# A change to a kernel

A Trainium2 kernel in raw Bass. Each change is traced through the code before it is run; then its result is given, and at the end why.

## The inputs

From the reference program:

~~~python
D_MODEL = 1024
BATCH = 1
SEQ = 512
DEPTH = 2
CTX_LEN = 256
GRID_W = 64
EPS = 1e-6
D_CONV = 512
CONV_WIDTH = 31
GLA_HEADS = 4
GLA_DK = 64
GLA_DV = 128
GLA_QK = GLA_HEADS * GLA_DK
GLA_V = GLA_HEADS * GLA_DV
GLA_RANK = 16
GLA_GATE_NORM = 16.0
GLA_CHUNK = 64
ATT_HEADS = 8
ATT_KV_HEADS = 2
ATT_GROUP = ATT_HEADS // ATT_KV_HEADS
ATT_HD = 64
ATT_Q = ATT_HEADS * ATT_HD
ATT_KV = ATT_KV_HEADS * ATT_HD
ATT_BLOCK = 128
ROPE_AXIS_DIM = ATT_HD // 2
ROPE_THETA = 10000.0
IN_SPLITS = (D_CONV, D_CONV, D_CONV,
             GLA_QK, GLA_QK, GLA_V, GLA_V, GLA_RANK, GLA_RANK,
             ATT_Q, ATT_KV, ATT_KV, ATT_Q,
             D_MODEL, D_MODEL, D_MODEL)
N_IN = sum(IN_SPLITS)
D_INNER = 2 * D_MODEL
D_MLSTM = D_INNER // 2
D_RET = D_INNER - D_MLSTM
N_HEADS_MLSTM = 4
N_HEADS_RET = 4
HD_M = D_MLSTM // N_HEADS_MLSTM
HD_R = D_RET // N_HEADS_RET
CONV_K = 4
CHUNK = 64
ROPE_BASE = 10000.0
D_IN_PROJ = 5 * D_MLSTM + 2 * N_HEADS_MLSTM + 4 * D_RET
def setup_inputs(seed=0):
    out = dict(first_inputs(seed))
    for name, value in second_inputs(seed + 1).items():
        if name != "x":
            out[name + "_2"] = value
    return out
def setup_inputs(seed=0):
    import zlib
    import numpy as np
    out = dict(_drawn_inputs(seed))
    spreads = {}
    factors = {'c_ctx': 2.73,
     'norm_g': 8.0,
     'b_mod': 6.256,
     'b_in': 8.0,
     'conv_dw_b': 8.0,
     'conv_ln_g': 8.0,
     'conv_ln_b': 8.0,
     'gla_b_gate': 7.698,
     'gla_norm_g': 8.0,
     'q_norm_g': 8.0,
     'k_norm_g': 8.0,
     'norm_g_2': 6.852,
     'conv_b_2': 190.577,
     'b_igate_2': 64.0,
     'gn_m_2': 60.093,
     'gn_r_2': 38.239,
     'final_g_2': 22.253}
    for name, (base, spread) in spreads.items():
        noise = np.random.default_rng([zlib.crc32(name.encode()), seed]).standard_normal(out[name].shape)
        drawn = base * np.exp(spread * noise) if base else spread * noise
        out[name] = jnp.asarray(drawn.astype(out[name].dtype))
    for name, factor in factors.items():
        out[name] = (out[name] * factor).astype(out[name].dtype)
    return out
~~~

## The kernel

This version passes the check below. Parts that the changes do not touch are left out, as marked.

~~~python
from contextlib import ExitStack
from itertools import chain
import numpy as np
import concourse.bass as bass
from concourse import mybir
F32 = mybir.dt.float32
I32 = mybir.dt.int32
ALU = mybir.AluOpType
ACT = mybir.ActivationFunctionType
AX = mybir.AxisListType
P = 128
D = 1024
KD = D // P
TC, TX = 256, 512
T = TC + TX
DEPTH = 2
EPS = 1e-6
HALF_PI = float(np.pi / 2)
C_VAL, C_GLU, C_CGATE, C_GQ, C_GK, C_GV, C_GG, C_LR, C_AQ, C_AK, C_AV, C_AG, C_M = (
    0, 512, 1024, 1536, 1792, 2048, 2560, 3072, 3104, 3616, 3744, 3872, 4384)
TAPS, PAD = 31, 15
GLA_CHUNK = 64
RANK = 16
C_MI, C_RQ = 5120, 5128
HEADS2, HD2, TAPS2 = 4, 256, 4
CH = 128
# ... lines 27 to 33 stand in the diff
    i = np.arange(P)
    c[:, K_ID:K_ID + P] = np.eye(P)
    c[:, K_HALF:K_HALF + P] = (i[:, None] // 64 == i[None] // 64) / 64.0
# ... lines 37 to 61 left out
    rope = np.stack([np.cos(ang), np.sin(ang)], 1).astype(np.float32)
    return c, m, rope
def mod_groups(l, a):
    todo = ([(0, g) for g in range(8, 12)] if l == 0 else []) + [(l + 1, g) for g in range(12)]
    n = len(todo) // 4
# ... lines 67 to 81 stand in the diff
            yield [("values", n, c)]
        yield [("turn", n, NCH - 1)]
# ... lines 84 to 95 left out
class Counts:
    def __init__(self, nc, ctx, known):
        self.nc, self.ctx, self.known, self.at, self.sems = nc, ctx, known, {}, {}
    def sem(self, name):
        if name not in self.sems:
            self.sems[name] = self.ctx.enter_context(self.nc.semaphore(name))
        return self.sems[name]
    def mark(self, key, name, count):
        assert key not in self.at, key
        self.at[key] = (name, count)
    def reached(self, key):
        if self.known is None:
            return self.sem("draft"), 1
        name, count = self.known[key]
        return self.sem(name), count
class Lane:
    def __init__(self, counts, eng, who):
        self.m, self.eng, self.who, self.name, self.n = counts, eng, who, None, {}
    def stage(self, name):
        self.name = f"{self.who}_{name}"
        self.n.setdefault(self.name, 0)
    def tell(self, key=None):
        self.n[self.name] += 1
        if key is not None:
            self.m.mark(key, self.name, self.n[self.name])
        return self.m.sem(self.name), 1
    def link(self, ins, key=None):
        ins.then_inc(*self.tell(key))
        self.eng.wait_ge(self.m.sem(self.name), self.n[self.name])
def write_program(nc, I, out, known):
    with ExitStack() as ctx:
        def sb(name, shape, dt=F32):
            return ctx.enter_context(nc.sbuf_tensor(name, shape, dt))
        m = Counts(nc, ctx, known)
        at = m.reached
        const = sb("const", [P, K_END])
        xT = sb("xT", [P, KD, T])
        hT = sb("hT", [P, KD, T])
        RING, SLOT = 4, 2048
        wring = sb("wring", [P, RING, SLOT])
        NSET = 7
        FIRST_SETS, LATER_SETS = [6, 0], [1, 2, 3, 4, 5]
        cols = sb("cols", [P, NSET, P])
        cT = sb("cT", [P, 24])
        modT = sb("modT", [P, 2, 24, 2])
        posi = sb("posi", [P, TX], I32)
        gsT = sb("gsT", [P, KD, 2])
        rstd = sb("rstd", [P, T])
        rope = sb("rope", [P, 2, TX])
# ... lines 145 to 147 left out
        arena = sb("arena", [P, A0 + A1 + A2])
        def cut(at, *shape):
            n = int(np.prod(shape))
            v = arena[:, at:at + n]
            if len(shape) == 2:
                v = v.rearrange("p (a b) -> p a b", b=shape[1])
            elif len(shape) == 3:
                v = v.rearrange("p (a b c) -> p a b c", b=shape[1], c=shape[2])
            return v, at + n
        res, _ = cut(0, 12, T)
# ... lines 158 to 174 left out
        gscan = sb("gscan", [P, T])
# ... lines 176 to 184 left out
        UO = {"c": 0, "x": TC + 2 * PAD}
        cg, _ = cut(A0 + A1, 4, T)
# ... lines 187 to 190 left out
        md, o = cut(A0 + 20 * T, 2, 512)
        assert o <= A0 + A1 + A2, o
        md_first, _ = cut(A0 + 15 * T, 2, 512)
        xin, _ = cut(A0, 6, D)
# ... lines 195 to 206 stand in the diff
        NM, o = cut(o, 260)
        HN, o = cut(o, 256)
        KW, o = cut(o, 256)
        C2, o = cut(o, 2, 260)
        UBs, o = cut(o, TX)
        rI, o = cut(o, TX)
        rF, o = cut(o, TX)
        rM, o = cut(o, TX)
# ... lines 215 to 228 stand in the diff
        ones = const[:, K_ONE:K_ONE + P]
        block = ctx.enter_context(nc.Block())
# ... lines 231 to 236 stand in the diff
        def set1(l):
            return [(I["norm_g"][l], 0, 8), (I["b_mod"][l], 8, 24),
# ... lines 239 to 253 left out
        def col(s, r):
            return cols[:, s, r:r + 1]
        @block.tensor
        def _(eng):
# ... lines 258 to 260 left out
            def claim(*banks):
                for b in banks:
                    if b in last_on:
                        eng.wait_ge(*at(("free", last_on.pop(b))))
            def next_bank(ring, key):
                turn_of[ring] += 1
                b = rings[0][ring][turn_of[ring] % len(rings[0][ring])]
                if b in last_on:
                    eng.wait_ge(*at(("free", last_on[b])))
# ... lines 270 to 272 left out
            def job(ring, key, mms):
                mms(bank[next_bank(ring, key)]).then_inc(*pe.tell(("full", key)))
            def weights(view, K, C, parts=None):
                n = len(plan)
                slot = wring[:, n % RING, 0:K * C].rearrange("p (k c) -> p k c", c=C)
# ... lines 278 to 281 left out
            def used(key):
                plan[-1][1] = key
            def wv(t, c0, C):
                return t[:, c0:c0 + C].rearrange("(k p) c -> p k c", p=P)
            def acc(parts):
                def mms(out):
                    for i, (o_, a, b_) in enumerate(parts):
                        last = eng.matmul(o_(out), a, b_, start=(i == 0), stop=(i == len(parts) - 1))
                    return last
                return mms
            def project(key, w, c, src, K, sg, ring="A", M=P):
                t0, n = SEG[sg]
                job(ring, key, acc([(lambda o_: o_[0:M, 0:n], w[:, k, c:c + M], src[:, k, t0:t0 + n])
                                    for k in range(K)]))
# ... lines 296 to 333 left out
            eng.wait_ge(*at("first rows in"))
# ... lines 335 to 357 left out
            def mod_finish(L, g):
                ncol = 2 if L < 2 else 1
                eng.wait_ge(*at(("mod summed", L, g)))
                i = mod_no[0] % 2
                mod_no[0] += 1
# ... lines 363 to 369 stand in the diff
            mod_no = [0]
            def square_sum(L, k):
                for i, sg in enumerate(["x", "c"] if L < 2 else ["x"]):
                    t0, n = SEG[sg]
                    eng.wait_ge(*at(("squares", L, sg, k)))
                    mm = eng.matmul(bank[4 + i][:, 0:n], ones, hT[:, k, t0:t0 + n], start=(k == 0), stop=(k == KD - 1))
                    mm.then_inc(*pe.tell(("ss", L, sg, k)))
            def gla_core(l, p, d, between, rate):
# ... lines 378 to 392 left out
                if d == 0 and (l, p) != (0, 0):
                    eng.wait_ge(*at(("gla out read", l if p else l - 1, 1 - p)))
# ... lines 395 to 403 left out
                for ui, u in enumerate(order):
# ... lines 405 to 408 left out
                    if outs:
                        eng.wait_ge(*at(("att masked", key, u)))
                        eng.wait_ge(*at(("gla v", l)))
                        for hh in range(2):
                            h = 2 * p + hh
                            c1 = col0 + (hh * 256 if sg == "c" else 0)
                            first = d == 0 and ((sg == "x" and u == 2) or (sg == "c" and u == 0 and hh == 0))
                            last = eng.matmul(accs[sg][hh][:, c1:c1 + P], gv[:, u, h * P:(h + 1) * P],
                                              AM[:, ui % 2, hh * P:(hh + 1) * P], start=first, stop=False,
                                              skip_group_check=True)
# ... lines 419 to 689 left out
            for l in range(DEPTH):
# ... lines 691 to 699 left out
                def gate_cols():
# ... lines 701 to 706 left out
                    eng.wait_ge(*at(("gate rows", l)))
                    job("A", ("gcols", l), mms)
                    def mms2(o_):
                        for h in range(4):
                            last = eng.matmul(o_[:, h * NCH:(h + 1) * NCH], const[0:4, K_SEL + h * P:K_SEL + (h + 1) * P],
                                              rI[0:4, P - 1:TX:P], start=True, stop=True)
                        return last
# ... lines 714 to 719 stand in the diff
                    q, v = qk2[b], vv[b]
                    if kind == "mod load":
                        if l < DEPTH - 1:
# ... lines 723 to 726 left out
                    elif kind == "out":
# ... lines 728 to 733 left out
                        eng.wait_ge(*at(("ys", l, 6)))
                        for k in range(14):
                            eng.matmul(bank[7 - j][:, 0:TX], w_out[j][:, k, :], ys[:, k, :], start=(k == 0), stop=False)
                    elif kind == "gates":
# ... lines 738 to 754 stand in the diff
                                                                     rU[0:4, :], start=True, stop=True))
                    else:
                        c = x[0]
                        k = (l, n, c)
                        ts = slice(c * P, (c + 1) * P)
                        W = HD2 if r else HD2 + 1
                        if kind == "scores":
                            eng.wait_ge(*at(("qk ready", l, n)))
                            job("V", ("s2", k), acc([(lambda o_: o_[:, 0:P], q[:, 2 + j, ts], q[:, j, ts]) for j in range(2)]))
                            if c < NCH - 1:
                                def mms(o_):
                                    for j in range(2):
                                        last = eng.transpose(o_[:, j * P:(j + 1) * P], q[:, 2 + j, ts], ident)
                                    return last
                                eng.wait_ge(*at(("qk ready", l, n)))
# ... lines 770 to 776 stand in the diff
                                job("V", ("inter", k), acc([(lambda o_: o_[:, 0:W], q[:, j, ts], C2[:, j, 0:W])
                                                            for j in range(2)]))
# ... lines 779 to 785 stand in the diff
                            def mms3(o_):
                                for j in range(2):
# ... lines 788 to 792 left out
                for j in range(OUT_EARLY):
                    key = ("y", L, j, "x")
                    eng.wait_ge(*at(("ys", l, 7)))
                    for k in range(14, 16):
                        mm = eng.matmul(bank[7 - j][:, 0:TX], w_out[j][:, k, :], ys[:, k, :], start=False, stop=(k == 15))
                    mm.then_inc(*pe.tell(("full", key)))
# ... lines 799 to 814 left out
            for u in range(4):
                for half in range(2):
# ... lines 817 to 821 left out
                    eng.wait_ge(*at(("h ready", 4, "x", KD - 1)))
                    job("A", ("final", u, half), mms)
        @block.scalar
        def _(eng):
            act = Lane(m, eng, "act")
            act.stage("start")
            def fn(out_, in_, func, key=None, **kw):
# ... lines 829 to 835 stand in the diff
                    evac(("xT", k, g), xT[:, k, t0:t0 + n], 0, n)
            evac(("cols", 6), cols[:, 6, :], 0, P)
            fn(cT[:, :], cols[:, 6, 8:32], ACT.Silu, ("cT",))
# ... lines 839 to 860 left out
            def tiles(name, l, dst, ntile, seg, func=ACT.Identity, b0=None, off=None, first=0):
                for j in range(first, first + ntile):
                    for sg in seg:
                        t0, n = SEG[sg]
                        t1 = off[sg] + PAD if off else t0
                        kw = {"bias": col(l, b0 + j)} if b0 is not None else {}
# ... lines 867 to 948 left out
            for l in range(DEPTH):
# ... lines 950 to 1059 left out
                for a in range(4):
                    mods = mod_groups(l, a)
# ... lines 1062 to 1078 left out
                            modulate(mods[2 + b_][0], [mods[2 + b_][1]])
                            act.stage("merge")
            act.stage("rotary")
# ... lines 1082 to 1088 stand in the diff
                head_of_layer(L)
                act.stage("cell_gates")
# ... lines 1091 to 1097 left out
                def silu(n, j):
                    eng.wait_ge(*at(("conv2", l, n, j)))
                    q = qk2[n % 2]
                    last = j == 3
                    cb = col(s, 96 + (8 if j >= 2 else 0) + 2 * (n % 4) + j % 2)
                    fn(q[:, j, :], q[:, j, :], ACT.Silu, ("qk ready", l, n) if last else None, bias=cb)
                for kind, n, *x in steps2():
# ... lines 1105 to 1109 left out
                    elif kind == "gates":
                        evac(("gcols", l), qcol[:, :, :, :], 0, 64)
                        fn(qcol[:, :, 0, :], qcol[:, :, 0, :], ACT.Exp)
# ... lines 1113 to 1144 stand in the diff
                    elif kind == "scores":
                        c = x[0]
                        k = (l, n, c)
                        if c < NCH - 1:
# ... lines 1149 to 1151 left out
                            elif n:
                                eng.wait_ge(*at(("full", ("dC", (l, n - 1, NCH - 2), 1))))
                            if not r:
                                eng.wait_ge(*at(("gate cols scaled", l)))
                            evac(("kT", k), KW, 0, HD2, ACT.Copy, scale=scale)
                            m.mark(("kw", k), *m.at[("free", ("kT", k))])
                    elif kind == "values":
                        c = x[0]
                        k = (l, n, c)
                        if c or n:
                            eng.wait_ge(*at(("hn", (l, n, c - 1) if c else (l, n - 1, NCH - 1))))
# ... lines 1163 to 1172 left out
        def _(eng):
            dve = Lane(m, eng, "dve")
            dve.stage("start")
            tt = lambda o_, a, b, op, key=None: dve.link(eng.tensor_tensor(o_, a, b, op), key)
            ts = lambda o_, a, s1, s2, op0, op1, key=None: dve.link(
# ... lines 1178 to 1182 left out
            M_, A_, S_ = ALU.mult, ALU.add, ALU.subtract
# ... lines 1184 to 1190 left out
            def modulate(L, g):
                i = len(mods_done) % 2
                slot, count = mod_slot[L, g]
                w = wring[:, slot, :].rearrange("p (k c) -> p k c", c=256)
                eng.wait_ge(m.sem(f"w_slot{slot}"), count)
                if len(mods_done) > 1:
# ... lines 1197 to 1203 stand in the diff
                            ("mod summed", L, g) if (c, k) == (ncol - 1, KD - 1) else None)
                mods_done.append((L, g))
            def norm(L):
# ... lines 1207 to 1209 left out
                if L < 4:
                    eng.wait_ge(*at(("free", (("mod", L), 7, 1))))
# ... lines 1212 to 1224 left out
            def gate_first(l, p, d):
# ... lines 1226 to 1229 left out
                eng.wait_ge(*at("gscan in"))
# ... lines 1231 to 1332 left out
            for l in range(DEPTH):
# ... lines 1334 to 1418 left out
                for a in range(4):
# ... lines 1420 to 1424 left out
                    for b_ in range(3):
                        eng.wait_ge(*at(("free", ("mout", l, a, b_, 1, last))))
# ... lines 1427 to 1430 left out
                eng.wait_ge(*at(("free", (("mod", l), 11, 1))))
# ... lines 1432 to 1443 left out
            PI = float(np.nextafter(np.float32(np.pi), np.float32(0)))
            cp(WT, posi[:, :])
            ts(WT, WT, const[:, K_FREQ:K_FREQ + 1], None, M_, None)
            ts(UBs, WT, float(1 / (2 * np.pi)), 12582912.0, M_, A_)
            ts(UBs, UBs, -12582912.0, None, A_, None)
# ... lines 1449 to 1458 stand in the diff
                dve.link(eng.memset(vv[b][:, :, HD2:HD2 + 1], 1.0))
            dve.link(eng.memset(small[0:4, 32:33], 0.0))
            dve.link(eng.memset(pre[:, :, 0:TAPS2 - 1], 0.0), ("pre zero", 0))
            for l in range(DEPTH):
# ... lines 1463 to 1468 stand in the diff
                eng.wait_ge(*at(("f ln", l)))
                eng.wait_ge(*at(("free", ("if", l))))
# ... lines 1471 to 1479 left out
                if l:
                    eng.wait_ge(*at(("pre read", l - 1, 7, 3)))
                    dve.link(eng.memset(pre[:, :, 0:TAPS2 - 1], 0.0), ("pre zero", l))
                def finish(n, c):
# ... lines 1484 to 1487 left out
                    src = NI
                    if c:
# ... lines 1490 to 1493 left out
                        src = NM
# ... lines 1495 to 1505 left out
                    if n or c:
                        eng.wait_ge(*at(("full", ("hT", (l, n, c - 1) if c else (l, n - 1, NCH - 1)))))
                    if not r:
# ... lines 1509 to 1512 left out
                        src = HN
                    dve.link(eng.bn_stats(small[:, 64:70], src[:, 0:HD2]))
                    dve.link(eng.bn_aggr(small[:, 54:56], small[:, 64:70]), ("var", k))
                    eng.wait_ge(*at(("sd", k)))
# ... lines 1517 to 1528 stand in the diff
                    elif kind == "ub":
                        kk = ("ub", l, n)
# ... lines 1531 to 1535 left out
                    elif kind == "scores":
# ... lines 1537 to 1539 left out
                        if n or c:
                            eng.wait_ge(*at(("full", ("intra", (l, n, c - 1) if c else (l, n - 1, NCH - 1)))))
# ... lines 1542 to 1549 left out
                    elif kind == "turn":
# ... lines 1551 to 1554 left out
                        eng.wait_ge(*at(("gates ready", l, n)))
                        for j in range(2):
                            y_ = ys[:, 2 * n + j, c * P:(c + 1) * P]
# ... lines 1558 to 1569 left out
        def _(eng):
            pool = Lane(m, eng, "pool")
            pool.stage("conv")
            def add_product(dst, src, w, scratch):
                pool.link(eng.tensor_scalar(scratch, src, w, 0.0, ALU.mult, ALU.add))
                pool.link(eng.tensor_tensor(dst, dst, scratch, ALU.add))
            for l in range(DEPTH):
# ... lines 1577 to 1580 left out
                for j in range(4):
                    for sg in segs(l):
# ... lines 1583 to 1586 left out
                        for t in range(TAPS):
                            src = up[:, j, UO[sg] + t:UO[sg] + t + n]
# ... lines 1589 to 1594 left out
                m.mark(("conv", l), pool.name, pool.n[pool.name])
            for l in range(DEPTH):
# ... lines 1597 to 1646 stand in the diff
                m.mark(key, name, 16 * n)
            eng.dma_start(const[:, :], I["const"]).then_inc(m.sem("const_in"), 16)
            sig("const_in", 1, "const in")
            eng.dma_start(xin[:, 2:6, :], I["x"][0].rearrange("(u p) d -> p u d", p=P)).then_inc(m.sem("x_in"), 16)
            eng.dma_start(xin[:, 0:2, :], I["ctx"][0].rearrange("(u p) d -> p u d", p=P)).then_inc(m.sem("x_in"), 16)
# ... lines 1652 to 1654 left out
            def load_rows(sets, sem):
                n_ = 0
                for s in sets:
                    if s in (2, 3):
                        eng.dma_start(rows[0:4 * TAPS, s, :], I["conv_dw_w"][s - 2].rearrange("t (j p) -> (t j) p", p=P))\
                           .then_inc(m.sem(sem), 16)
# ... lines 1661 to 1663 left out
                    for v, r0, n in whole:
                        eng.dma_start(rows[r0:r0 + n, s, :], v.rearrange("(r p) -> r p", p=P)).then_inc(m.sem(sem), 16)
                        n_ += 1
                    for v, r0 in halves:
                        for hf in range(2):
                            eng.dma_start(rows[r0:r0 + 1, s, hf * 64:hf * 64 + 64], v.unsqueeze(0)).then_inc(m.sem(sem), 16)
                            n_ += 1
                    if s < 2:
                        for d in range(2):
                            eng.dma_start(rows[B_LR:B_LR + 1, s, 32 * d:32 * d + RANK],
                                          I["b_in"][s, C_LR + RANK * d:C_LR + RANK * (d + 1)].unsqueeze(0)).then_inc(m.sem(sem), 16)
# ... lines 1675 to 1693 left out
            eng.dma_start(gscan[:, :], I["gscan"]).then_inc(m.sem("gscan_in"), 16)
            sig("gscan_in", 1, "gscan in")
            eng.dma_start(rope[:, :, :], I["rope"]).then_inc(m.sem("rope_in"), 16)
# ... lines 1697 to 1730 left out
    const, gscan, rope = shape_constants()
# ... lines 1732 to 1740 left out
    nc, _ = program(program(None)[1])
    r = _run(nc, [arrays], core_ids=[0])
    return r.results[0]["out_0"]
~~~

## The check

Each version is built for the chip and then run in the instruction-level simulator with its race detector on. The run must end, and the outputs must be finite and agree with the reference within bounds. A version can fail by a data race, a semaphore race, a deadlock, NaN or inf, wrong values, a read of memory that it has not written, or a refusal by the build. The simulator fills memory that was never written with NaN and refuses most reads of bytes that still belong to an earlier tile. The race detector takes semaphore waits and drains, with what follows from them, as order. Queue order serves between TensorE's matmuls and transposes, except in the row-tile case below; on another engine it does not order a compute instruction's write after an earlier compute instruction's read, whatever the distance. It also counts as data races, when nothing orders them, two engines on one PSUM bank and 32-partition quadrant, reads included; two matmuls from different row tiles of one tiling mode into one bank and quadrant; and two Pool instructions in which different Q7 cores both read or both write the same 16 partitions, the cores being counted from each operand's start partition. A wait on an engine's compute instruction covers its earlier compute instructions. Most reads of SBUF or PSUM bytes last written under another tensor's name are refused, padding included.

## Change 1, to the kernel above

~~~diff
--- before.py
+++ after.py
@@ -27,7 +27,9 @@
 NCH = TX // CH
 HEAD_TILES = [("k", 0), ("k", 1), ("q", 0), ("q", 1), ("q", 2), ("q", 3)]
 OUT_EARLY = 3
-K_ID, K_HALF, K_ONE, K_PERM, K_CAUS, K_ANTI, K_NEG, K_DEC, K_XI, K_ZETA, K_GCH, K_FREQ, K_SEL, K_END = np.cumsum(
+GROUPS2 = [5, 4]
+SEQ2 = [(l, n, i) for l in range(DEPTH) for n in range(2 * HEADS2) for i in range(GROUPS2[n // HEADS2])]
+K_ID, K_ONE, K_HALF, K_PERM, K_CAUS, K_ANTI, K_NEG, K_DEC, K_XI, K_ZETA, K_GCH, K_FREQ, K_SEL, K_END = np.cumsum(
     [0, 128, 128, 128, 128, 128, 128, 128, 512, 4, 4, 4, 1, 512]).tolist()
 def shape_constants():
     c = np.zeros((P, K_END), np.float32)
@@ -67,15 +69,16 @@
     return todo[a * n:(a + 1) * n]
 def steps2():
     def proj(n):
-        yield [("load", n, 0), ("qk", n, 0)]
-        yield [("qk", n, 1)] + [("mod", n, 2 * n - 3)] * (2 <= n < 8)
-        yield [("load", n, 1), ("qk", n, 2)]
-        yield [("qk", n, 3)]
-        yield [("load", n, 2), ("v", n, 0), ("v", n, 1)]
-        yield [("v", n, 2), ("v", n, 3)] + [("mod load", n, 2 * n - 2)] * (1 <= n < 7)
-        for b in range(1 if n // 4 else 2):
-            yield [("load", n, 3 + b), ("gate", n, b, 0)]
-            yield [("gate", n, b, 1)] + [("mod", n, 2 * n - 2), ("mod load", n, 2 * n - 1)] * (b == 0 and 1 <= n < 7)
+        for i in range(GROUPS2[n // 4]):
+            yield [("load", n, i), ("products", n, i)]
+            mods = []
+            if i == 0 and 2 <= n < 8:
+                mods = [("mod", n, 2 * n - 3)]
+            elif i == 2 and 1 <= n < 7:
+                mods = [("mod load", n, 2 * n - 2)]
+            elif i == 3 and 1 <= n < 7:
+                mods = [("mod", n, 2 * n - 2), ("mod load", n, 2 * n - 1)]
+            yield [("corners", n, i)] + mods
     def core(n):
         for c in range(NCH):
             yield ([("ub", n)] if c == 0 and n < 4 else []) + [("scores", n, c)] + ([("turn", n, c - 1)] if c else [])
@@ -195,12 +198,13 @@
         rows, _ = cut(0, NSET, P)
         xout, _ = cut(0, 4, D)
         ys, o = cut(0, 16, TX)
+        ys_flat = arena[:, 0:16 * TX]
         pre, o = cut(o, 4, TX + TAPS2 - 1 + 1)
         qk2, vv = [None] * 2, [None] * 2
         for b in range(2):
             qk2[b], o = cut(o, 4, TX)
             vv[b], o = cut(o, NCH, 260)
-        zt, o = cut(o, TX)
+        zt, o = cut(o, 2, TX)
         WT, o = cut(o, TX)
         SW, o = cut(o, P)
         NI, o = cut(o, 260)
@@ -215,14 +219,27 @@
         rB, o = cut(o, TX)
         rU, o = cut(o, TX)
         rW, o = cut(o, TX)
+        md2, o = cut(o, 2, 256)
+        tw = [[None] * 3, [None] * 3]
+        for b, i in ((0, 0), (0, 1), (1, 0), (1, 1)):
+            tw[b][i], o = cut(o, 4, P)
+        tw[0][2] = cols[:, 0:4, :]
+        tw[1][2] = const[:, K_HALF:K_HALF + 4 * P].rearrange("p (a b) -> p a b", b=P)
         assert o <= A0 + A1 + A2, (o, A0 + A1 + A2)
+        U1 = gscan[:, TX:TX + TX // 2]
+        U2, W2 = posi[:, 0:256].bitcast(F32), posi[:, 256:512].bitcast(F32)
+        HALF = TX // 2
+        hsum = [hT[:, 0:4, 0:HALF], hT[:, 4:8, 0:HALF], xT[:, 0:4, 0:HALF], xT[:, 4:8, 0:HALF]]
+        quarter = [[hT[:, 4 * kh:4 * kh + 4, TC + th * HALF:TC + (th + 1) * HALF] for kh in range(2)] for th in range(2)]
+        pre_flat = pre.rearrange("p a b -> p (a b)")
+        zt_flat = zt.rearrange("p a b -> p (a b)")
         qcol = sb("qcol", [P, NCH, 4, 4])
         decc = sb("decc", [P, 4, NCH])
         ps = ctx.enter_context(nc.psum_tensor("ps", [P, 8, 512], F32))
         bank = [ps[:, i, :] for i in range(8)]
         NARROW, WIDE = {"A": [0, 1], "V": [2, 3]}, {"A": [0, 1, 4, 5], "V": [2, 3, 6, 7]}
         GLA_RINGS = {"A": [0, 1, 7], "V": [2, 3]}
-        CELL = {"A": [0, 1, 4, 6, 7], "V": [2, 3, 5]}
+        CELL, CELL_PRODUCTS = {"A": [6, 7], "V": [2, 3, 5]}, [0, 1, 4]
         LAST_HEAD = {"A": [0, 1, 4], "V": [2, 3]}
         turn_of, last_on, bank_of = {"A": 0, "V": 0}, {}, {}
         ident = const[:, K_ID:K_ID + P]
@@ -231,6 +248,7 @@
         landed = [0] * RING
         starts, plan = [], []
         mod_slot = {}
+        pair_slot = {}
         SEG = {"x": (TC, TX), "c": (0, TC)}
         def segs(l):
             return ["x", "c"] if l < DEPTH - 1 else ["x"]
@@ -363,7 +381,7 @@
                 for j in range(2):
                     def mms(o_):
                         for c in range(ncol):
-                            last = eng.matmul(o_[:, c:c + 1], (md_first if (L, g) < (0, 8) else md)[:, i, c * 256 + j * P:c * 256 + (j + 1) * P], ones[:, 0:1],
+                            last = eng.matmul(o_[:, c:c + 1], (md2 if L > 2 else md_first if (L, g) < (0, 8) else md)[:, i, c * 256 + j * P:c * 256 + (j + 1) * P], ones[:, 0:1],
                                               start=True, stop=True)
                         return last
                     job("A", (("mod", L), g, j), mms)
@@ -714,6 +732,37 @@
                     job("A", ("decay", l), mms2)
                 w2 = None
                 w_out, out_plan = [], []
+                def product(region, a, b_, first, turned):
+                    for u in range(2 if turned else 1):
+                        for k in range(4):
+                            o_, lhs, rhs = (region[:, u * P:(u + 1) * P], a[:, k, u * P:(u + 1) * P], b_[:, k, :]) if turned else (
+                                region, b_[:, k, :], a[:, k, :])
+                            mm = eng.matmul(o_, lhs, rhs, start=first and u == 0 and k == 0, stop=k == 3, skip_group_check=True)
+                    return mm
+                def products(k, w):
+                    t1, t2, _ = tw[SEQ2.index(k) % 2]
+                    x_, y_ = (CELL_PRODUCTS[(2 * SEQ2.index(k) + z) % 3] for z in range(2))
+                    turned = k[2] == 2
+                    claim(x_)
+                    product(bank[x_][:, 0:HALF], quarter[0][0], w[:, 0:4, 0:P], True, turned)
+                    eng.wait_ge(*at(("pair sums", k)))
+                    eng.wait_ge(*at(("h sums", l)))
+                    product(bank[x_][:, HALF:TX], hsum[1], t2, False, turned).then_inc(*pe.tell(("p16", k)))
+                    claim(y_)
+                    product(bank[y_][:, 0:HALF], hsum[2], w[:, 0:4, P:2 * P], True, turned)
+                    product(bank[y_][:, HALF:TX], hsum[0], t1, False, turned).then_inc(*pe.tell(("p5", k)))
+                    bank_of["left", k], bank_of["right", k] = bank[x_], bank[y_]
+                    last_on[x_], last_on[y_] = ("left", k), ("right", k)
+                def corners(k, w):
+                    t4 = tw[SEQ2.index(k) % 2][2]
+                    turned = k[2] == 2
+                    eng.wait_ge(*at(("u2", k)))
+                    product(bank_of["left", k][:, 0:HALF], quarter[0][1], w[:, 4:8, 0:P], False, turned)\
+                        .then_inc(*pe.tell(("full", ("left", k))))
+                    eng.wait_ge(*at(("c22", k)))
+                    product(bank_of["right", k][:, 0:HALF], quarter[1][1], t4, False, turned)
+                    product(bank_of["right", k][:, HALF:TX], hsum[3], w[:, 4:8, P:2 * P], False, turned)\
+                        .then_inc(*pe.tell(("full", ("right", k))))
                 for kind, n, *x in steps2():
                     h, r, b = n % 4, n // 4, n % 2
                     base = C_RQ if r else 0
@@ -738,17 +787,14 @@
                         gate_cols()
                     elif kind == "load":
                         w2 = weights(wv(wi, base + x[0] * D + h * HD2, HD2), KD, HD2)
-                    elif kind == "qk":
-                        project(("qk", l, n, x[0]), w2, (x[0] % 2) * P, hT, KD, "x")
-                        used(("full", ("qk", l, n, x[0])))
-                    elif kind == "v":
-                        u = x[0]
-                        job("A", ("v2", l, n, u), acc([(lambda o_: o_[:, 0:HD2], hT[:, k, TC + u * P:TC + (u + 1) * P],
-                                                        w2[:, k, :]) for k in range(KD)]))
-                        used(("full", ("v2", l, n, u)))
-                    elif kind == "gate":
-                        project(("gate2", l, n, x[0], x[1]), w2, x[1] * P, hT, KD, "x")
-                        used(("full", ("gate2", l, n, x[0], x[1])))
+                        slot = (len(plan) - 1) % RING
+                        pair_slot[l, n, x[0]] = slot, landed[slot]
+                        group_plan = len(plan) - 1
+                    elif kind == "products":
+                        products((l, n, x[0]), w2)
+                    elif kind == "corners":
+                        corners((l, n, x[0]), w2)
+                        plan[group_plan][1] = ("full", ("right", (l, n, x[0])))
                     elif kind == "ub":
                         eng.wait_ge(*at(("gate rows", l)))
                         job("V", ("ub", l, n), lambda o_: eng.matmul(o_[:, 0:TX], const[0:4, K_SEL + h * P:K_SEL + (h + 1) * P],
@@ -770,7 +816,8 @@
                                 job("A", ("kT", k), mms)
                         elif kind == "values":
                             eng.wait_ge(*at(("sw", k)))
-                            eng.wait_ge(*at(("v2 ready", l, n)))
+                            eng.wait_ge(*at(("free", ("left", (l, n, 2)))))
+                            eng.wait_ge(*at(("free", ("right", (l, n, 2)))))
                             job("A", ("intra", k), lambda o_: eng.matmul(o_[:, 0:W], SW[:, :], v[:, c, 0:W], start=True, stop=True))
                             if c > 0:
                                 eng.wait_ge(*at(("C", (l, n, c - 1), 1)))
@@ -779,7 +826,6 @@
                             if c < NCH - 1:
                                 for j in range(2):
                                     eng.wait_ge(*at(("kw", k)))
-                                    eng.wait_ge(*at(("v2 ready", l, n)))
                                     job("V", ("dC", k, j), lambda o_: eng.matmul(o_[:, 0:W], KW[:, j * P:(j + 1) * P], v[:, c, 0:W],
                                                                                  start=True, stop=True))
                         elif kind == "turn":
@@ -829,7 +875,10 @@
                 act.link(eng.activation(out_, in_, func, **kw), key)
             def evac(key, out_, lo, n, func=ACT.Copy, rows_=slice(0, P), **kw):
                 eng.wait_ge(*at(("full", key)))
-                fn(out_, bank_of[key][rows_, lo:lo + n], func, ("free", key), **kw)
+                src = bank_of[key][rows_, lo:lo + n]
+                if len(out_.shape) == 3:
+                    src = src.rearrange("p (a b) -> p a b", b=out_.shape[2])
+                fn(out_, src, func, ("free", key), **kw)
             for k in range(KD):
                 for g in ("x", "c"):
                     t0, n = SEG[g]
@@ -1082,7 +1131,7 @@
             eng.wait_ge(*at(("angles", 0)))
             fn(rope[:, 1, :], WT, ACT.Sin)
             eng.wait_ge(*at(("angles", 1)))
-            fn(rope[:, 0, :], zt, ACT.Sin, ("rotary",))
+            fn(rope[:, 0, :], zt[:, 0, :], ACT.Sin, ("rotary",))
             for l in range(DEPTH):
                 L = 2 + l
                 s = L + 2
@@ -1113,32 +1162,34 @@
                         fn(qcol[:, :, 1, :], qcol[:, :, 1, :], ACT.Exp, scale=-1.0)
                         fn(qcol[:, :, 2, :], qcol[:, :, 2, :], ACT.Exp, ("gate cols", l))
                         evac(("decay", l), decc[:, :, :], 0, 16, ACT.Exp)
-                    elif kind == "qk":
-                        j = x[0]
-                        if n or l:
-                            eng.wait_ge(*at(("pre read", l, n - 1, j) if n else ("pre read", l - 1, 7, j)))
-                        if r:
-                            evac(("qk", l, n, j), pre[:, j, 0:TX], 0, TX)
+                    elif kind == "products":
+                        k = (l, n, x[0])
+                        eng.wait_ge(*at(("p16", k)))
+                        fn(U1, bank_of["left", k][:, 0:HALF], ACT.Copy, ("u1", k))
+                    elif kind == "corners":
+                        i = x[0]
+                        key = ("left", (l, n, i))
+                        if i < 2:
+                            if n or l:
+                                eng.wait_ge(*at(("pre read", l, n - 1, 2 * i) if n else ("pre read", l - 1, 7, 2 * i)))
+                            p0 = 0 if r else TAPS2 - 1
+                            evac(key, pre[:, 2 * i, p0:p0 + HALF], 0, HALF)
+                        elif i == 2:
+                            evac(key, vv[b][:, 0:2, 0:P], 0, HALF)
+                        elif i == 3:
+                            f = ACT.Silu if r else ACT.Sigmoid
+                            evac(key, ys[:, 2 * n, 0:HALF], 0, HALF, f)
+                            eng.wait_ge(*at(("free", ("right", (l, n, i)))))
+                            fn(ys_flat[:, 2 * n * TX + HALF:2 * (n + 1) * TX], ys_flat[:, 2 * n * TX + HALF:2 * (n + 1) * TX], f,
+                               ("gates ready" if r else "gate o", l, n))
                         else:
-                            evac(("qk", l, n, j), pre[:, j, TAPS2 - 1:TAPS2 - 1 + TX], 0, TX)
-                            if j:
-                                silu(n, j - 1)
-                    elif kind == "v":
-                        u = x[0]
-                        if not r and u == 0:
-                            silu(n, 3)
-                        evac(("v2", l, n, u), vv[b][:, u, 0:HD2], 0, HD2)
-                        if u == NCH - 1:
-                            m.mark(("v2 ready", l, n), *m.at[("free", ("v2", l, n, u))])
-                    elif kind == "gate":
-                        b_, j = x
-                        key = ("gate2", l, n, b_, j)
-                        if b_ == 1:
-                            if n or j:
-                                eng.wait_ge(*at(("zt free", l, n, j)))
-                            evac(key, zt, 0, TX, ACT.Silu)
-                        else:
-                            evac(key, ys[:, 2 * n + j, :], 0, TX, ACT.Silu if r else ACT.Sigmoid)
+                            if n:
+                                eng.wait_ge(*at(("gates ready", l, n - 1)))
+                            evac(key, zt_flat[:, 0:HALF], 0, HALF, ACT.Silu)
+                            eng.wait_ge(*at(("free", ("right", (l, n, i)))))
+                            fn(zt_flat[:, HALF:], zt_flat[:, HALF:], ACT.Silu, ("gate z", l, n))
+                        if not r and i:
+                            silu(n, i - 1)
                     elif kind == "ub":
                         eng.wait_ge(*at(("wt logs", l, n)))
                         fn(WT, WT, ACT.Exp, ("wt", l, n))
@@ -1197,7 +1248,7 @@
                     eng.wait_ge(*at(("full", (("mod", mods_done[-2][0]), mods_done[-2][1], 1))))
                 ncol, col0 = (2, 0) if L < 2 else (1, 16)
                 for c in range(ncol):
-                    sums = (md_first if (L, g) < (0, 8) else md)[:, i, c * 256:(c + 1) * 256]
+                    sums = (md2 if L > 2 else md_first if (L, g) < (0, 8) else md)[:, i, c * 256:(c + 1) * 256]
                     ts(sums, w[:, 0, :], cT[:, col0 + 8 * c:col0 + 8 * c + 1], None, M_, None)
                     for k in range(1, KD):
                         stt(sums, w[:, k, :], cT[:, col0 + 8 * c + k:col0 + 8 * c + k + 1], sums, M_, A_,
@@ -1449,10 +1500,11 @@
             for c_ in (C1, C2_, C3):
                 stt(WT, UBs, -c_, WT, M_, A_)
             ts(WT, WT, PI, -PI, ALU.min, ALU.max, ("angles", 0))
-            ts(zt, WT, HALF_PI, None, A_, None)
-            ts(UBs, zt, PI, -2 * float(np.pi), ALU.is_gt, M_)
-            tt(zt, zt, UBs, A_)
-            ts(zt, zt, PI, -PI, ALU.min, ALU.max, ("angles", 1))
+            zr = zt[:, 0, :]
+            ts(zr, WT, HALF_PI, None, A_, None)
+            ts(UBs, zr, PI, -2 * float(np.pi), ALU.is_gt, M_)
+            tt(zr, zr, UBs, A_)
+            ts(zr, zr, PI, -PI, ALU.min, ALU.max, ("angles", 1))
             dve.link(eng.memset(gscan[0:4, 0:TX], 1.0))
             dve.link(eng.memset(gscan[0:4, 0:TX:CH], 0.0))
             for b in range(2):
@@ -1463,6 +1515,13 @@
                 L = 2 + l
                 s = L + 2
                 norm(L)
+                dve.stage("h_sums")
+                for k in range(KD):
+                    eng.wait_ge(*at(("h ready", L, "x", k)))
+                tt(hsum[0], quarter[1][0], quarter[1][1], A_)
+                tt(hsum[1], hsum[0], quarter[0][0], S_)
+                tt(hsum[2], quarter[0][0], quarter[1][0], S_)
+                tt(hsum[3], quarter[0][1], hsum[1], S_, ("h sums", l))
                 dve.stage("cell_gates")
                 R = slice(0, 4)
                 v3 = lambda x_: x_[R, :].rearrange("p (a b) -> p a b", b=CH)
@@ -1517,12 +1576,56 @@
                     rcp(small[:, 57:58], small[:, 56:57])
                     ts(HN, src[:, 0:HD2], small[:, 54:55], small[:, 57:58], S_, M_, ("hn", k))
                 for kind, n, *x in steps2():
-                    h, r = n % 4, n // 4
+                    h, r, b = n % 4, n // 4, n % 2
                     if kind == "mod load":
                         if l < DEPTH - 1:
                             dve.stage("modulation")
                             modulate(L + 1, x[0])
                             dve.stage("cell")
+                    elif kind == "products":
+                        i = x[0]
+                        k = (l, n, i)
+                        left, right = bank_of["left", k], bank_of["right", k]
+                        eng.wait_ge(*at(("u1", k)))
+                        tt(U2, left[:, HALF:TX], U1, A_, ("u2", k))
+                        eng.wait_ge(*at(("p5", k)))
+                        tt(W2, right[:, 0:HALF], U2, A_)
+                        if i < 2 and (n or l):
+                            for j in (2 * i, 2 * i + 1):
+                                eng.wait_ge(*at(("pre read", l, n - 1, j) if n else ("pre read", l - 1, 7, j)))
+                        if i < 2:
+                            p0 = HALF if r else HALF + TAPS2 - 1
+                            c22 = pre[:, 2 * i + 1, p0:p0 + HALF]
+                        elif i == 2:
+                            c22 = vv[b][:, 2:4, P:2 * P]
+                        else:
+                            if i == 4 and n:
+                                eng.wait_ge(*at(("gates ready", l, n - 1)))
+                            c22 = ys[:, 2 * n + 1, HALF:TX] if i == 3 else zt[:, 1, HALF:TX]
+                        d_, w_ = right[:, HALF:TX], W2
+                        if i == 2:
+                            d_, w_ = (z.rearrange("p (a b) -> p a b", b=P) for z in (d_, w_))
+                        tt(c22, d_, w_, A_, ("c22", k))
+                    elif kind == "corners":
+                        i = x[0]
+                        k = (l, n, i)
+                        right = bank_of["right", k]
+                        eng.wait_ge(*at(("full", ("right", k))))
+                        if i == 2:
+                            u_ = U2.rearrange("p (a b) -> p a b", b=P)
+                            tt(vv[b][:, 2:4, 0:P], right[:, 0:HALF].rearrange("p (a b) -> p a b", b=P), u_, A_)
+                            tt(vv[b][:, 0:2, P:2 * P], right[:, HALF:TX].rearrange("p (a b) -> p a b", b=P), u_, A_, ("free", ("right", k)))
+                        else:
+                            if i < 2:
+                                a0 = 2 * i * (TX + TAPS2) + HALF + (0 if r else TAPS2 - 1)
+                                both = pre_flat[:, a0:a0 + 2 * (HALF + TAPS2)].rearrange("p (a b) -> p a b", b=HALF + TAPS2)[:, :, 0:HALF]
+                            elif i == 3:
+                                a0 = 2 * n * TX + HALF
+                                both = ys_flat[:, a0:a0 + TX].rearrange("p (a b) -> p a b", b=HALF)
+                            else:
+                                both = zt_flat[:, HALF:HALF + TX].rearrange("p (a b) -> p a b", b=HALF)
+                            tt(both, right.rearrange("p (a b) -> p a b", b=HALF), U2.unsqueeze(1).broadcast_to([P, 2, HALF]), A_,
+                               ("free", ("right", k)))
                     elif kind == "gates":
                         eng.wait_ge(*at(("gate cols", l)))
                         ts(qcol[:, :, 2, :], qcol[:, :, 2, :], 1.0 / 16, None, M_, None, ("gate cols scaled", l))
@@ -1597,50 +1700,66 @@
                 L = 2 + l
                 s = L + 2
                 pool.stage("cell")
+                def pair_sums(k):
+                    at_ = SEQ2.index(k)
+                    slot, count = pair_slot[k]
+                    w = wring[:, slot, :].rearrange("p (k c) -> p k c", c=2 * P)
+                    t1, t2, t4 = tw[at_ % 2]
+                    eng.wait_ge(m.sem(f"w_slot{slot}"), count)
+                    if at_ >= 2:
+                        eng.wait_ge(*at(("full", ("right", SEQ2[at_ - 2]))))
+                    pool.link(eng.tensor_tensor(t1, w[:, 0:4, P:2 * P], w[:, 0:4, 0:P], ALU.subtract))
+                    pool.link(eng.tensor_tensor(t2, w[:, 4:8, P:2 * P], t1, ALU.subtract))
+                    pool.link(eng.tensor_tensor(w[:, 0:4, P:2 * P], w[:, 4:8, P:2 * P], w[:, 0:4, P:2 * P], ALU.subtract))
+                    pool.link(eng.tensor_tensor(t4, w[:, 4:8, 0:P], t2, ALU.subtract), ("pair sums", k))
+                def taps(n, j):
+                    h, q = n % 4, qk2[n % 2]
+                    eng.wait_ge(*at(("free", ("left", (l, n, j // 2)))))
+                    eng.wait_ge(*at(("free", ("right", (l, n, j // 2)))))
+                    if n >= 2:
+                        eng.wait_ge(*at(("full", ("hT", (l, n - 2, NCH - 1)))))
+                    eng.wait_ge(*at(("pre zero", l)))
+                    for t in range(TAPS2):
+                        src = pre[:, j, t:t + TX]
+                        w = col(s, 32 + 16 * t + (8 if j >= 2 else 0) + 2 * h + j % 2)
+                        if t == 0:
+                            pool.link(eng.tensor_scalar(q[:, j, :], src, w, None, ALU.mult))
+                        else:
+                            add_product(q[:, j, :], src, w, UBs)
+                    m.mark(("conv2", l, n, j), pool.name, pool.n[pool.name])
+                    m.mark(("pre read", l, n, j), pool.name, pool.n[pool.name])
+                def turned_pair(n, i):
+                    q = qk2[n % 2]
+                    eng.wait_ge(*at(("free", ("left", (l, n, i)))))
+                    eng.wait_ge(*at(("free", ("right", (l, n, i)))))
+                    eng.wait_ge(*at(("full", ("hT", (l, n - 2, NCH - 1)))))
+                    eng.wait_ge(*at(("rotary",)))
+                    a, b_ = pre[:, 2 * i, 0:TX], pre[:, 2 * i + 1, 0:TX]
+                    for out_, x1, x2, op in ((q[:, 2 * i, :], a, b_, ALU.subtract), (q[:, 2 * i + 1, :], b_, a, ALU.add)):
+                        pool.link(eng.tensor_tensor(out_, x1, rope[:, 0, :], ALU.mult))
+                        pool.link(eng.tensor_tensor(UBs, x2, rope[:, 1, :], ALU.mult))
+                        pool.link(eng.tensor_tensor(out_, out_, UBs, op))
+                    for j in (2 * i, 2 * i + 1):
+                        m.mark(("pre read", l, n, j), pool.name, pool.n[pool.name])
+                    if i:
+                        m.mark(("qk ready", l, n), pool.name, pool.n[pool.name])
+                pair_sums((l, 0, 0))
                 for kind, n, *x in steps2():
-                    h, r, b = n % 4, n // 4, n % 2
-                    q = qk2[b]
-                    if kind == "qk":
-                        j = x[0]
-                        eng.wait_ge(*at(("free", ("qk", l, n, j))))
-                        if n >= 2:
-                            eng.wait_ge(*at(("full", ("hT", (l, n - 2, NCH - 1)))))
-                        if not r:
-                            eng.wait_ge(*at(("pre zero", l)))
-                            for t in range(TAPS2):
-                                src = pre[:, j, t:t + TX]
-                                w = col(s, 32 + 16 * t + (8 if j >= 2 else 0) + 2 * h + j % 2)
-                                if t == 0:
-                                    pool.link(eng.tensor_scalar(q[:, j, :], src, w, None, ALU.mult))
-                                else:
-                                    add_product(q[:, j, :], src, w, UBs)
-                            m.mark(("conv2", l, n, j), pool.name, pool.n[pool.name])
-                            m.mark(("pre read", l, n, j), pool.name, pool.n[pool.name])
-                        elif j % 2:
-                            eng.wait_ge(*at(("rotary",)))
-                            a, b_ = pre[:, j - 1, 0:TX], pre[:, j, 0:TX]
-                            for out_, x1, x2, op in ((q[:, j - 1, :], a, b_, ALU.subtract), (q[:, j, :], b_, a, ALU.add)):
-                                pool.link(eng.tensor_tensor(out_, x1, rope[:, 0, :], ALU.mult))
-                                pool.link(eng.tensor_tensor(UBs, x2, rope[:, 1, :], ALU.mult))
-                                pool.link(eng.tensor_tensor(out_, out_, UBs, op))
-                            for jj in (j - 1, j):
-                                m.mark(("pre read", l, n, jj), pool.name, pool.n[pool.name])
-                            if j == 3:
-                                m.mark(("qk ready", l, n), pool.name, pool.n[pool.name])
-                    elif kind == "gate" and not r:
-                        b_, j = x
-                        if b_ == 1:
-                            eng.wait_ge(*at(("free", ("gate2", l, n, 1, j))))
-                            pool.link(eng.tensor_tensor(ys[:, 2 * n + j, :], ys[:, 2 * n + j, :], zt, ALU.mult))
-                            if j == 0:
-                                m.mark(("zt free", l, n, 1), pool.name, pool.n[pool.name])
-                            else:
-                                m.mark(("gates ready", l, n), pool.name, pool.n[pool.name])
-                                if n < 3:
-                                    m.mark(("zt free", l, n + 1, 0), pool.name, pool.n[pool.name])
-                    elif kind == "gate" and x[1] == 1:
-                        eng.wait_ge(*at(("free", ("gate2", l, n, 0, 1))))
-                        m.mark(("gates ready", l, n), *m.at[("free", ("gate2", l, n, 0, 1))])
+                    h, r = n % 4, n // 4
+                    if kind == "products":
+                        i = x[0]
+                        if i == 0 and 0 < n <= 4:
+                            eng.wait_ge(*at(("gate o", l, n - 1)))
+                            eng.wait_ge(*at(("gate z", l, n - 1)))
+                            y_ = ys[:, 2 * n - 2:2 * n, :]
+                            pool.link(eng.tensor_tensor(y_, y_, zt, ALU.mult), ("gates ready", l, n - 1))
+                        later = SEQ2[SEQ2.index((l, n, i)) + 1:][:1]
+                        if later and later[0][0] == l:
+                            pair_sums(later[0])
+                        if i and not r:
+                            taps(n, i - 1)
+                        elif 0 < i < 3:
+                            turned_pair(n, i - 1)
         @block.sync
         def _(eng):
             def sig(name, n, key):
~~~

### Trace

1. Hunks in order.
- Constants: K_ONE and K_HALF swap places; GROUPS2 and SEQ2 appear.
- `steps2`: qk/v/gate steps become `products`/`corners`, 5 groups for n<4 and 4 after.
- Arena: zt doubles, md2 and four 512-column tw buffers are added; the third buffers alias `cols[:, 0:4]` and `const[:, K_HALF:K_HALF+512]`; U1 is in gscan, U2/W2 in posi, hsum in hT/xT.
- Rings: A becomes [6,7], products take banks 0,1,4.
- `mod_finish` and `modulate`: md2 when L>2.
- PE: `product`, `products`, `corners`; waits for v change.
- ACT: evac reshape, U1 copy, left-corner evacuations, gates.
- DVE: h sums, U2, W2, c22, corners.
- Pool: `pair_sums`, `taps`, `turned_pair`, gate multiply; the old per-step waits go.

2. Algebra. t1=W12-W11, t2=W22-t1, W12 is replaced by W22-W12, t4=W21-t2. hsum = S1=A21+A22, S2=S1-A11, S3=A11-A21, S4=A12-S2. Left bank: P1=A11·W11 and P6=S2·t2; U2=P1+P6. Right bank: P7=S3·(W22-W12) and P5=S1·t1. W2=U2+P7 and c22=W2+P5, the right C22. Corners: left half 0 gains A12·W21, giving C11. Right half 0 gains A22·t4, so C21=U2+P7+A22·t4, with t4 carrying the negative sign. Right half 1 gains S4·W22, so C12=U2+P5+P3. All four agree with Winograd's form.

3. Placement. pre rows are 516 long. For i=1, r=0: a0=2·516+256+3, and the second piece is 260 further, at 3·516+3, the start of row 3. That is C12 (features 1, time 0), while the first piece is C21. ys and zt rows are 512, pieces 256 apart: right. For i=2, turned, left goes to vv[0:2,0:128], c22 to vv[2:4,128:256], and the two corners to the other two blocks. Right.

4. PSUM flags. Only the first matmul of half 0 starts. The Trainium skill's PSUM page says this clears the bits of the whole 2 KiB bank in the written quadrants, so half 1 and u=1 overwrite on their first touch, and the corners add where bits are set. The second half never starts, so P1 keeps its bits. Closed by `start=first and u == 0 and k == 0`.

5. Bank sharing. ACT reads left after p16; PE moves to the other bank. DVE reads left after u1, PE writes left again after u2, ACT evacuates after full-left. Right is read by DVE alone, after p5, and PE returns after c22. With three banks, pair 0 takes 0,1, pair 1 takes 4,0, pair 2 takes 1,4; each `claim` of a bank still in `last_on` waits for its free mark. No collision here.

6. Slots and deadlock. At products(n,i) Pool waits for the next load. The loads run 0,1,2,mod,3,mod,4; four before load 4 is load 2, finished by its corners. Four before the next head's load 2 is the mod load 2n-1, summed by DVE in the previous head. Pair_sums at_ waits for full-right of at_-2, already passed on PE. No cycle.

7. Old values of vv, pre and zt. vv for n is written by DVE after its turns of n-2, in program order with links. pre waits on `("pre read", ...)`. zt waits on `("gates ready", l, n-1)`. U2 is read by the corners before the next products step on DVE. These close. UBs is written by Pool only after the free marks, behind DVE's angles.

8. Constants. Offsets become ID 0, ONE 128, HALF 256, PERM 384, CAUS 512, ANTI 640, NEG 768. The alias covers 256..767, so ONE and NEG survive. Whether the cell's scores read CAUS is in lines left out; no clash is printed.

9. First-half buffers against the first pair sums. `pair_sums((l, 0, 0))` with l=0 has at_=0. Its only wait is `eng.wait_ge(m.sem(f"w_slot{slot}"), count)`, since `if at_ >= 2` is false. Pool's previous work is the conv stage of the first part. The old Pool code began the cell with `("free", ("qk", l, n, j))`, which lay behind norm(2); that wait is gone. Does the weight's arrival order the write behind the last first-part users? wring has RING=4 slots, so a load depends on the use of the entry four earlier, which, unless four or more other loads come between, belongs to the last merge (a=3). It does not depend on norm(2) by any printed line.

10. What it writes. t1 and t2 fall in the arena. Adding: ys 8192, pre 2064, qk2/vv 6176, zt 1024, then WT through rW, reach 23232; md2 ends at 23744, so tw[0][0] is 23744..24255 and tw[0][1] 24256..24767. With A0 at least the 12·768=9216 of res (its value is left out), md starts at 24576 if A0=9216, and overlaps t2 by 192 columns. md serves L=2 modulation in that same merge. t4 is cols sets 0 to 3, and set 1 holds layer 1's bias columns, read by ACT through `col(l, ...)`. Pair sums at_=1 likewise write const and the arena with only a w_slot wait.

11. Can something else order it? ACT's and DVE's last merge work is signalled to PE, and PE's use of a slot lets the DMA start. Whether the loads prefetched four deep can land while PE, ACT and DVE are in the merge's last entries is not shown by the printed lines. The start conditions of the loads are in lines left out, and may add a wait; none is printed.

12. `h sums` themselves wait for all `("h ready", L, "x", k)`, behind the norm, so DVE's writes to hT and xT are ordered after the first part. Pool has no such wait.

13. Weighing. The arithmetic, banks and slots hold. The weak place is Pool's first two pair sums, writing aliased cols, const and arena space with only a weight-arrival wait. The forecast is a data race there; the hidden load conditions and the hidden order of the last merge leave a real chance of a pass.

Verdict before the run: it fails with a data race (chance of passing: 45 in 100).

### Result

The version passed the check.

## Why change 1 passed

A near version failed with a data race:

~~~text
PsumBankConflict: PSUM bank conflict (core 0): Activation READ(ps) and the earlier PE WRITE(ps) both use PSUM bank 0, partitions 0-31, and nothing orders them: the earlier instruction is PE instruction #3951 and engine Activation is only synchronized with PE instructions through #3947.
Prior Instruction I-5930 :  PE Matmult out=[dt.float32@ps_set+256:[[4096, 128], [1, 256]]] in=[dt.float32@hT_set+5376:[[6144, 128], [1, 256]], dt.float32@arena_set+24640:[[25856, 128], [1, 128]]] start_tensor_calc=False stop_tensor_calc=True tile_size=(128, 128) tile_position=(0, 0)  update:S[pe_proj2]++1
[cut]
~~~

From that version to this one (the hunks that bear on the fault; 3 others are left out):

~~~diff
--- before.py
+++ after.py
@@ -745,10 +745,10 @@
                     turned = k[2] == 2
                     claim(x_)
-                    product(bank[x_][:, 0:HALF], quarter[0][0], w[:, 0:4, 0:P], True, turned).then_inc(*pe.tell(("p1", k)))
+                    product(bank[x_][:, 0:HALF], quarter[0][0], w[:, 0:4, 0:P], True, turned)
                     eng.wait_ge(*at(("pair sums", k)))
                     eng.wait_ge(*at(("h sums", l)))
                     product(bank[x_][:, HALF:TX], hsum[1], t2, False, turned).then_inc(*pe.tell(("p16", k)))
                     claim(y_)
-                    product(bank[y_][:, 0:HALF], hsum[2], w[:, 0:4, P:2 * P], True, turned).then_inc(*pe.tell(("p7", k)))
+                    product(bank[y_][:, 0:HALF], hsum[2], w[:, 0:4, P:2 * P], True, turned)
                     product(bank[y_][:, HALF:TX], hsum[0], t1, False, turned).then_inc(*pe.tell(("p5", k)))
                     bank_of["left", k], bank_of["right", k] = bank[x_], bank[y_]
@@ -1166,5 +1165,5 @@
                     elif kind == "products":
                         k = (l, n, x[0])
-                        eng.wait_ge(*at(("p1", k)))
+                        eng.wait_ge(*at(("p16", k)))
                         fn(U1, bank_of["left", k][:, 0:HALF], ACT.Copy, ("u1", k))
                     elif kind == "corners":
@@ -1589,8 +1588,7 @@
                         left, right = bank_of["left", k], bank_of["right", k]
                         eng.wait_ge(*at(("u1", k)))
-                        eng.wait_ge(*at(("p16", k)))
                         tt(U2, left[:, HALF:TX], U1, A_, ("u2", k))
-                        eng.wait_ge(*at(("p7", k)))
-                        tt(W2, right[:, 0:HALF], U2, A_, ("w2", k))
+                        eng.wait_ge(*at(("p5", k)))
+                        tt(W2, right[:, 0:HALF], U2, A_)
                         if i < 2 and (n or l):
                             for j in (2 * i, 2 * i + 1):
~~~

The easiest place to break is a bank holding two products. P1 fills the left half, then P6 the right half. ACT copies P1 into U1 under `eng.wait_ge(*at(("p16", k)))`, the increment on P6's last matmul.

The near version gave P1 its own increment and let ACT wait on `("p1", k)`. Its message shows ACT reading bank 0, synchronized only through PE #3947, against #3951. That matmul writes `ps_set+256` from `hT_set+5376`, which is k=3 of `hsum[1]` (7 × 768), and `arena_set+24640`, which is k=3 of t2. It is P6's last matmul; the gap of four matches its four matmuls. The columns are disjoint, but the rule in the Trainium skill's PSUM page and in the stated check is bank and 32-partition quadrant, not address.

The same rule governs right: the near version read P7 after `("p7", k)` while P5 could still be filling the bank. Here DVE waits on `("p5", k)` first, and PE returns only after `("c22", k)`. On left, PE returns after `("u2", k)`, which itself follows `("u1", k)`. Only the ACT read is named by the run; the right-bank conflict is not run.

On a chip. No chip run of this version is shown, and a pass in the simulator leaves that open.

The trace in hindsight. The forecast was wrong. Step 13 is the fault: from `eng.wait_ge(m.sem(f"w_slot{slot}"), count)` as the only wait, it forecast a data race on Pool's first writes. That wait follows a DMA whose own start condition stands in lines left out. The absence of a printed wait there was treated as evidence of a race. The detector found none in this version, so some order exists on the simulated run; the printed lines do not show which. Step 11 stated this gap, yet step 13 kept the forecast of a data race.

Step 10's overlap of t2 (24256 to 24767) with md rests on an assumed A0 of 9216. Its t2 start is right: the message's 24640 less 3 × 128 is 24256.

Step 5 gave the right order for the deciding banks and named p16, but did not say that a wait for P1 alone would collide with P6. Step 7 credits all writes of vv to DVE, though `evac(key, vv[b][:, 0:2, 0:P], 0, HALF)` is ACT's, and never visits U1.

To carry over. When two products share one PSUM bank as halves, check that every reader on another engine waits for the last matmul into the bank that PE issues without first waiting for that reader, not only for the one that produced its half. A wait on a DMA's semaphore inherits the order of that DMA's start, so an unprinted start condition supports neither a race nor its absence.
